# A change to a kernel

A Trainium2 kernel in raw Bass. Each change is traced through the code before it is run; then its result is given, and at the end why.

## The inputs

From the reference program:

~~~python
D_MODEL = 1024
BATCH = 1
SEQ = 256
DEPTH = 2
GRID_W = 64
CTX_LEN = 256
N_MIXERS = 3
HEAD_DIM = 64
ROPE_BASE = 10000.0
ROPE_PAIRS_PER_AXIS = HEAD_DIM // 4
Q_BLOCK = 128
NORM_EPS = 1e-6
NEG_INF = -1e30
DIFF_HEADS = D_MODEL // (2 * HEAD_DIM)
NA_HEADS = D_MODEL // HEAD_DIM
NA_KH_MAX = 8
NA_KW = 16
SWA_HEADS = D_MODEL // HEAD_DIM
SWA_KV_HEADS = SWA_HEADS // 4
SWA_WINDOW = 128
D_FF = 2816
CONV_W = 3
N_LAYERS_A = (DEPTH + N_MIXERS - 1) // N_MIXERS
N_LAYERS_B = (DEPTH + N_MIXERS - 2) // N_MIXERS
N_LAYERS_C = (DEPTH + N_MIXERS - 3) // N_MIXERS
N_BRANCH = 4
BRANCH_WIDTH = D_MODEL // N_BRANCH
NSA_HEADS = BRANCH_WIDTH // HEAD_DIM
NSA_CMP_LEN = 32
NSA_CMP_STRIDE = 16
NSA_CMP_HIDDEN = 2 * HEAD_DIM
NSA_SEL_LEN = 64
NSA_N_SEL = 16
NSA_WINDOW = 512
NSA_FORCE_BONUS = 1.0e4
POOL_WINDOWS = (2, 4, 8, 16)
POOL_GROUP = BRANCH_WIDTH // len(POOL_WINDOWS)
CONV_WIDTH = 3
FOX_HEADS = BRANCH_WIDTH // HEAD_DIM
ROPE_THETA = 500000.0
ROPE_DIM = HEAD_DIM // 4
def setup_inputs(seed=0):
    out = dict(first_inputs(seed))
    for name, value in second_inputs(seed + 1).items():
        if name != "x":
            out[name + "_2"] = value
    return out
def setup_inputs(seed=0):
    import zlib
    import numpy as np
    out = dict(_drawn_inputs(seed))
    spreads = {}
    factors = {'cmp_pos_2': 4.752, 'cmp_b1_2': 23.454, 'cmp_b2_2': 8.0}
    for name, (base, spread) in spreads.items():
        noise = np.random.default_rng([zlib.crc32(name.encode()), seed]).standard_normal(out[name].shape)
        drawn = base * np.exp(spread * noise) if base else spread * noise
        out[name] = __import__('jax').numpy.asarray(drawn.astype(out[name].dtype))
    for name, factor in factors.items():
        out[name] = (out[name] * factor).astype(out[name].dtype)
    return out
~~~

## The kernel

This version passes the check below. Parts that the changes do not touch are left out, as marked.

~~~python
from contextlib import ExitStack
import concourse.bass as bass
import numpy as np
from concourse import mybir
F32 = mybir.dt.float32
F32R = mybir.dt.float32r
U32 = mybir.dt.uint32
ALU = mybir.AluOpType
ACT = mybir.ActivationFunctionType
AX = mybir.AxisListType.X
P = 128
D = 1024
DT = 8
FF = 2816
FT = 22
HALF_FT = 11
# ... lines 17 to 43 left out
def small_plan():
    at, n = {}, 0
# ... lines 46 to 49 left out
    ):
        at[name] = n
        n += w
    return at, n
SM, NSM = small_plan()
def const_plan():
    at, n = {}, 0
# ... lines 57 to 59 left out
    ):
        at[name] = n
        n += w
    return at, n
CO, NCO = const_plan()
LATE = {"c2": 0, "s2": 256, "causal": 512, "icnt": 640, "cb2v": 1152, "poolw": 1280, "w2": 1792}
NLATE = 2304
def constants():
# ... lines 68 to 72 left out
    def put(name, a):
        a = np.asarray(a, np.float32)
        to, at = (late, LATE) if name in LATE else (c, CO)
        to[:, at[name]:at[name] + a.shape[1]] = a
# ... lines 77 to 107 left out
    rows = [[on * at_row(1), on * (at_row(0) - at_row(1)), on * (at_row(2) + at_row(3))]
            for on in (1.0 * (p % 64 < 32), 1.0 * (p % 64 >= 32))]
# ... lines 110 to 115 stand in the diff
        keys.append(key)
        every.append(pool_every)
        if run:
            runs.append(key)
    def add_ada(b, k):
        add(("ada", b, k), run=False)
    def run_ada(b, k):
        runs.append(("ada", b, k))
    late_ada = iter(range(DT))
    for i in range(8):
        add(("qkv", 0, i), 1 if i < 3 else 2)
        for _ in range((0, 0, 0, 2, 2, 2, 1, 1)[i]):
            k = next(late_ada)
            add_ada(1, k)
            run_ada(1, k)
    for i in range(4):
        add(("qkv", 0, 8 + i), 1)
    for k in range(DT):
        add_ada(2, k)
        run_ada(2, k)
# ... lines 136 to 160 stand in the diff
        add(("wo", 1, i), 1000)
    for j in range(FT):
        add(("up", 1, j), 1000)
# ... lines 164 to 184 left out
    return keys, every, runs
MERGE_ORDER = (1, 2, 0, 3)
KEYS, POOL_EVERY, RUNS = unit_orders()
UNIT_OF = {k: n for n, k in enumerate(KEYS)}
NU = len(KEYS)
def unit_shape(key):
    kind, l = key[0], key[1]
    if kind == "ada":
# ... lines 193 to 202 left out
def unit_products(key):
# ... lines 204 to 206 left out
    if kind == "qkv":
        return 1 if l == 1 and key[2] < 4 else 2
    if kind in ("wo", "up"):
        return 2 if l == 0 else 1
    return 1
SHAPE = [unit_shape(k) for k in KEYS]
# ... lines 213 to 217 left out
def product(key, j=0):
    return GEMM_BEFORE[key] + j + 1
def product_end(v):
    return GEMM_BEFORE[KEYS[v]] + unit_products(KEYS[v])
SPLIT_UNITS = [v for v, k_ in enumerate(KEYS) if k_[0] != "ada"]
SPLIT_AT = {v: u for u, v in enumerate(SPLIT_UNITS)}
def lo_plan():
    on_pool = [[KEYS[v] == ("wo", 0, 0), v in SPLIT_AT and SPLIT_AT[v] % POOL_EVERY[v] == 0] for v in range(NU)]
    count = {False: 0, True: 0}
    value = []
    for v in range(NU):
        if v not in SPLIT_AT:
# ... lines 230 to 261 left out
def split_base(n):
    return DT * sum(SPLIT_HALVES[:SPLIT_NORMS.index(n)])
def bass_two_block_decoder(nc, wstream, first, small, consts, late, rpb, xin, out):
    ctx = ExitStack()
    with ctx:
# ... lines 267 to 278 left out
        TMP = sb("TMP", [P, 10, 512])
# ... lines 280 to 284 left out
        STAT = sb("STAT", [P, 12, 20])
# ... lines 286 to 288 left out
        ONES = sb("ONES", [P, 2])
# ... lines 290 to 325 left out
        bank += [ctx.enter_context(nc.psum_tensor(f"ps{i}", [P, 512], F32))[:, :] for i in range(4, 8)]
        NB, AB = bank[6], bank[7]
# ... lines 328 to 335 left out
        IDENT = const_at("ident", 0, 128)
        ONE, MHALF = ONES[:, 0:1], ONES[:, 1:2]
# ... lines 338 to 353 left out
        ada_row, ada_fin, ada_par, amod = (sem(n) for n in ("ada_row", "ada_fin", "ada_par", "amod"))
# ... lines 355 to 362 left out
        mix_v, mix_p, o_sq, o_ms, o_rs, o_norm, o_tr, o_hi, o_lo = (
            sem(n) for n in ("mix_v", "mix_p", "o_sq", "o_ms", "o_rs", "o_norm", "o_tr", "o_hi", "o_lo"))
# ... lines 365 to 378 left out
        def load_unit(e, v):
            size = SHAPE[v][0] * SHAPE[v][1]
            if v >= 3 and v - 3 not in SPLIT_AT:
                e.wait_ge(gemm, product(KEYS[v - 3]))
# ... lines 383 to 388 left out
        def split_hi(e, u):
            if u >= len(SPLIT_UNITS):
                return
            v = SPLIT_UNITS[u]
            e.wait_ge(d_raw[v % 3], 16 * (v // 3 + 1))
            if u >= 3:
                e.wait_ge(gemm, product_end(SPLIT_UNITS[u - 3]))
            for h in range(2):
                a, z = cut(v, h)
                e.activation(WH[:, u % 3, a:z], RAW[:, v % 3, a:z], ACT.Copy).then_inc(w_hi, 1)
        def split_lo(e, u, pool):
            if u >= len(SPLIT_UNITS):
                return
            v = SPLIT_UNITS[u]
            for h in range(2):
                if LO_ON_POOL[v][h] == pool:
                    a, z = cut(v, h)
                    e.wait_ge(w_hi, 2 * u + h + 1)
                    e.tensor_tensor(WL[:, u % 3, a:z], RAW[:, v % 3, a:z], WH[:, u % 3, a:z].bitcast(F32),
                                    ALU.subtract).then_inc(w_lo_p if pool else w_lo_v, 1)
# ... lines 409 to 422 left out
        def pe_ada(e, b, k):
            v = UNIT_OF["ada", b, k]
            if k == 0 and b == 1:
                e.wait_ge(f_par, DT)
            elif k == 0:
                e.wait_ge(ada_par, b - 1)
            e.wait_ge(d_raw[v % 3], 16 * (v // 3 + 1))
            for j in range(4):
                mm = e.matmul(AB[32 * j:32 * j + 32, :], CB[:, k, :], RAW[:, v % 3, 512 * j:512 * j + 512],
                              start=k == 0, stop=k == DT - 1)
            mm.then_inc(gemm, 1)
        def act_ada_row(e, b):
            e.wait_ge(gemm, product(("ada", b, DT - 1)))
            if b >= 2:
                e.wait_ge(ada_fin, b - 1)
            e.activation(TMP[:, 9, :], AB[:, :], ACT.Copy).then_inc(ada_row, 1)
        def pe_ada_turn(e, b):
            e.wait_ge(ada_row, b)
            for q in range(4):
                mm = e.transpose(AB[:, q * P:q * P + P], TMP[:, 9, q * P:q * P + P], IDENT)
            mm.then_inc(ada_fin, 1)
        def dve_ada(e, b):
            l, t = b // 3, 16 * (b % 3)
            bias = small_at("adab", 48 * l + t, 16).rearrange("p (j q) -> p j q", j=4).unsqueeze(3)
            e.wait_ge(ada_fin, b)
            e.tensor_tensor(ADA[:, l, t:t + 16, :].rearrange("p (j q) v -> p j q v", j=4),
                            AB[:, :].rearrange("p (q j s) -> p j q s", q=4, j=4)[:, :, :, 0:2],
                            bias.to_broadcast([P, 4, 4, 2]), ALU.add).then_inc(ada_par, 1)
        def dve_gain(e, l, which):
            p = 1 if which == 0 else 4
            g = small_at("nmix" if which == 0 else "nffn", 8 * l, 8).unsqueeze(2).to_broadcast([P, 8, 2])
            e.wait_ge(ada_par, ada_done(l, p))
# ... lines 455 to 471 left out
        def act_first_row(e, j):
# ... lines 473 to 475 left out
            e.activation(TMP[:, 9, 0:256], AB[:, 0:256], ACT.Copy).then_inc(f_row, 1)
# ... lines 477 to 528 left out
        def pe_sums(e, n, m):
            if m == PRESUM[n] - 1:
                t = sum_tile(n)
                e.wait_ge(sq_acc, presums_before(n) + PRESUM[n] - 1)
            elif m < PRESUM[n]:
                return
            else:
                t = sq_tile(n, m)
                wait_square(e, n, m)
            first = m <= max(PRESUM[n] - 1, 0)
            width = 2 if n == 5 else 1
            for q in range(NORM_T[n] // P):
                mm = e.matmul(NB[:, width * q:width * q + width], t[:, q * P:q * P + P], GSQ[:, m, :] if n == 5 else ONE,
                              start=first and q == 0, stop=m == DT - 1, skip_group_check=True)
            mm.then_inc(sq_sum, 1)
# ... lines 544 to 571 left out
        def pe_rs_rows(e, n):
# ... lines 573 to 575 left out
            for q in range(rs_columns(n)):
                mm = e.matmul(NB[:, q * P:q * P + P], RS[:, q:q + 1].to_broadcast([P, P]), IDENT, start=True, stop=True)
# ... lines 578 to 586 left out
        def dve_scale(e, n, m):
# ... lines 588 to 594 left out
            if m >= 3:
                lo, at = (n_lo_p, (m - 3) // 2) if (m - 3) % 2 else (n_lo_v, (m - 3) // 2)
                e.wait_ge(lo, base // 2 + at * H + H)
# ... lines 598 to 600 left out
        def act_norm(e, n, m, free):
# ... lines 602 to 606 left out
            elif m == 0 and n < 4:
                e.wait_ge(ada_par, ada_done(n // 2, 0 if n % 2 == 0 else 3))
# ... lines 609 to 651 left out
        def pe_wide(e, key, outs, T, xh, xl, wait_x, abreast=False):
# ... lines 653 to 685 left out
        def nothing(k):
# ... lines 687 to 695 left out
        def pe_qkv(e, l):
            n = 2 * l
            late_ada = iter(range(DT))
            for u, i in enumerate(QKV_ORDER[l]):
                b = qk_slot(u)
                if l == 0 and u < 3:
# ... lines 702 to 707 stand in the diff
                else:
                    pe_wide(e, ("qkv", l, i), [bank[b][:, :], bank[b + 1][:, :]], 512, NH, NL, wait_x, u == 0)
                if l == 0:
                    for _ in range((0, 0, 0, 2, 2, 2, 1, 1)[i]):
                        pe_ada(e, 1, next(late_ada))
            for i in range(4):
                b = qk_slot(8 + i)
                if l == 0 and i == 1:
                    pe_ada_turn(e, 1)
# ... lines 717 to 720 left out
                pe_tall(e, ("qkv", l, 8 + i), [bank[b], bank[b + 1]], 256, nothing)
        def act_qkv(e, l):
            for u, i in enumerate(QKV_ORDER[l]):
                key = ("qkv", l, i)
                split_hi(e, ahead(key))
# ... lines 726 to 730 left out
                else:
                    for j in range(2):
                        m = 2 * (i % 4) + j
                        o = bank[b + j]
                        e.wait_ge(gemm, product(key, j))
# ... lines 736 to 742 stand in the diff
                        if n >= 4:
                            e.wait_ge(rot_v, 3 * (n - 4) + 1)
                            e.wait_ge(rot_c, n - 3)
# ... lines 746 to 751 stand in the diff
                for q in range(2):
# ... lines 753 to 759 stand in the diff
                split_lo(e, ahead(("qkv", l, i)), False)
                dst = Q[0] if i < 4 else K[0]
                for j in range(2 if l == 0 else 0):
# ... lines 763 to 768 left out
                    e.wait_ge(rot_v, 3 * n + 1)
                    e.tensor_tensor(s, s, const_at("s1", 0, 256), ALU.mult).then_inc(rot_v, 1)
# ... lines 771 to 779 stand in the diff
                split_lo(e, ahead(("qkv", l, i)), True)
                dst = Q[0] if i < 4 else K[0]
# ... lines 782 to 784 left out
                    e.tensor_tensor(dst[:, m, 0:256], TMP[:, n % 4, 0:256], const_at("c1", 0, 256),
                                    ALU.mult).then_inc(rot_c, 1)
# ... lines 787 to 793 stand in the diff
            qt = QT[j % 4]
            k0 = 0 if qt < 2 else 256
            return j // 4, qt, k0, 512 - k0
        def each_step(n, oldest, jobs):
            return [(age, n - age) for age in range(oldest, -1, -1) if 0 <= n - age < jobs]
        DIFF_STEPS = 43
        POOL_MIX = [j for j in range(32) if QT[j % 4] == 1 or QT[j % 4] == 3 and j % 8 == 7]
        def wait_mix(e, j):
            p = sum(1 for x in POOL_MIX if x <= j)
            if j in POOL_MIX:
# ... lines 804 to 822 stand in the diff
                            e.wait_ge(att_o, j - 1)
                        o = bank[5 + j % 2][:, 0:P]
# ... lines 825 to 828 left out
                    if age == 4:
# ... lines 830 to 832 left out
                        for k in range(nk // P):
                            mm = e.transpose(bank[4][:, k * P:k * P + P], PP[:, j % 4, k * P:k * P + P], IDENT)
                        mm.then_inc(att_tr, 1)
                    if age == 0:
# ... lines 837 to 847 left out
                if n < DT:
                    pe_ada(e, 2, n)
                if n == 9:
                    pe_ada_turn(e, 2)
        def act_diff(e):
            e.wait_ge(rot_c, 16)
            for n in range(DIFF_STEPS):
                for age, j in each_step(n, 11, 32):
                    h, qt, k0, nk = diff_job(j)
                    if age == 11 and qt == 3:
                        e.wait_ge(o_tr, h + 1)
                        if h == 0:
                            e.wait_ge(gemm, product(("qkv", 0, 11), 1))
                            e.wait_ge(lam_v, 7)
                        e.activation(NH[:, h, :], AB[:, :], ACT.Copy, scale=LAMV[:, 1:2]).then_inc(o_hi, 1)
                    if age == 7:
# ... lines 864 to 866 left out
                        e.activation(JUNK[:, :], TMP[:, 7 + h % 2, qt * P:qt * P + P], ACT.Square,
                                     accum_out=STAT[:, 8 + h % 2, qt:qt + 1]).then_inc(o_sq, 1)
                    if age == 4:
# ... lines 870 to 873 left out
                    if age == 1:
# ... lines 875 to 879 left out
                        for i in range(2):
                            e.activation(PP[:, j % 4 if i == 0 else 4 + j % 3, 0:nk], bank[2 * (j % 2) + i][:, 0:nk],
                                         ACT.Exp, bias=STAT[:, j % 8, i:i + 1],
                                         accum_out=STAT[:, j % 8, 2 + i:3 + i]).then_inc(att_exp, 1)
                if n == 8:
                    act_ada_row(e, 2)
                if n in (34, 36):
                    split_hi(e, SPLIT_AT[UNIT_OF["wo", 0, (n - 34) // 2]])
        def dve_diff(e):
            for n in range(DIFF_STEPS):
                for age, j in each_step(n, 11, 32)[::-1]:
                    h, qt, k0, nk = diff_job(j)
                    S = lambda a, z: STAT[:, j % 8, a:z]
                    T = lambda a, z: STAT[:, 8 + h % 2, a:z]
                    if age == 1:
# ... lines 895 to 897 left out
                    if age == 3:
# ... lines 899 to 907 left out
                    if age == 6:
                        e.wait_ge(att_pv, j + 1)
                        if j % 4 == 0 and h >= 2:
                            e.wait_ge(o_tr, h - 1)
                        e.tensor_scalar(TMP[:, 7 + h % 2, qt * P:qt * P + P], bank[5 + j % 2][:, 0:P],
                                        S(4, 5), None, ALU.mult).then_inc(att_o, 1)
                    if age == 8 and qt == 3:
                        e.wait_ge(o_sq, 4 * h + 4)
                        e.tensor_scalar(T(8, 12), T(0, 4), 1.0 / P, EPS, ALU.mult, ALU.add).then_inc(o_ms, 1)
                    if age == 11 and qt == 3:
                        e.wait_ge(o_hi, h + 1)
                        e.scalar_tensor_tensor(out=NL[:, h, :], in0=AB[:, :], scalar=LAMV[:, 1:2],
                                               in1=NH[:, h, :].bitcast(F32), op0=ALU.mult,
                                               op1=ALU.subtract).then_inc(o_lo, 1)
                if n == 9:
                    dve_ada(e, 2)
                if n == 36:
                    split_lo(e, SPLIT_AT[UNIT_OF["wo", 0, 1]], False)
        def pool_diff(e):
            for n in range(DIFF_STEPS):
                for age, j in each_step(n, 11, 32):
                    h, qt, k0, nk = diff_job(j)
                    if age == 3 and j in POOL_MIX:
                        p0, p1 = PP[:, j % 4, 0:nk], PP[:, 4 + j % 3, 0:nk]
                        e.wait_ge(att_r, 2 * j + 2)
                        e.tensor_tensor(p1, p1, STAT[:, j % 8, 6:7].to_broadcast([P, nk]), ALU.mult).then_inc(mix_p, 1)
                        e.wait_ge(mix_p, 2 * POOL_MIX.index(j) + 1)
                        e.tensor_tensor(p0, p0, p1, ALU.add).then_inc(mix_p, 1)
                    if age == 8 and qt == 3:
                        e.wait_ge(o_ms, h + 1)
                        e.tensor_tensor(STAT[:, 8 + h % 2, 16:20], STAT[:, 8 + h % 2, 8:12], MHALF.to_broadcast([P, 4]),
                                        ALU.pow).then_inc(o_rs, 1)
                    if age == 9 and qt == 3:
                        e.wait_ge(o_rs, h + 1)
                        o4 = TMP[:, 7 + h % 2, :].rearrange("p (q w) -> p q w", q=4)
                        e.tensor_tensor(o4, o4, STAT[:, 8 + h % 2, 16:20].unsqueeze(2).to_broadcast([P, 4, P]),
                                        ALU.mult).then_inc(o_norm, 1)
                if n == 34:
                    split_lo(e, SPLIT_AT[UNIT_OF["wo", 0, 0]], True)
        QK1, EXP1, R1, PV1, PT1, TR1, MAX1, SC1, OL1 = 64, 64, 64, 32, 32, 32, 32, 24, 8
# ... lines 948 to 951 left out
            return (PA if p % 4 < 2 else TMP)[:, 2 * (p % 2) + e2, :]
        def na_pt(p, e2):
# ... lines 954 to 960 stand in the diff
                base = 64 + ((r * 16 + 4 * ch) * 4) * 31 + 15 - 63
                src = bass.AP(rpb.tensor, base, [[1, 64], [31, 16], [1, 64]])
                p0 = 64 * (r % 2)
                e.dma_start(BR[p0:p0 + 64, r // 2, :, :], src).then_inc(d_bias, 16)
        def pool_bias(e, ch, qt):
            rev = bass.AP(BR[:, :, :, :].tensor, 1024 * qt + 63, [[2048, P], [64, 16], [-1, 64]])
            e.wait_ge(d_bias, 64 * (ch + 1))
            if ch >= 2:
                e.wait_ge(att_mask, 8 * (ch - 1))
            e.tensor_tensor(BI[:, ch % 2, qt, :, :], rev, const_at("mna", 0, 64).unsqueeze(1).to_broadcast([P, 16, 64]),
                            ALU.add).then_inc(bias_sb, 1)
        def pe_na(e):
            for n in range(NA_STEPS):
                p = n - 4
                if 0 <= p < 16:
                    for e2 in range(2):
# ... lines 977 to 979 left out
                        for k in range(4):
                            c = slice(k * P, k * P + P)
                            mm = e.transpose(bank[4 + e2][:, c], na_p(p, e2)[:, c], IDENT)
                        mm.then_inc(att_tr, 1)
                p = n - 5
                if 0 <= p < 16:
                    m, qt = na_pair(p)
                    e.wait_ge(att_pt, PT1 + 2 * p + 2)
                    if p >= 2:
                        e.wait_ge(o_lo, OL1 + p - 1)
# ... lines 990 to 996 left out
                if p < 16:
# ... lines 998 to 1003 left out
                    for e2 in range(2):
                        ps = slice(64 * e2, 64 * e2 + 64)
                        e.matmul(bank[2 * (p % 2) + e2][:, :], Q[1][ps, m, qt * P:qt * P + P], K[1][ps, m, :], start=True,
# ... lines 1007 to 1014 stand in the diff
                        e.wait_ge(att_tr, TR1 + 2 * p + e2 + 1)
# ... lines 1016 to 1019 left out
                if 0 <= p < 16:
                    m, qt = na_pair(p)
                    e.wait_ge(att_pv, PV1 + p + 1)
                    if p == 0:
                        e.wait_ge(gemm, product(("qkv", 1, 11), 1))
                    e.activation(NH[:, m, qt * P:qt * P + P], na_out(p), ACT.Copy).then_inc(o_hi, 1)
                p = n - 1
                if 0 <= p < 16:
                    if p >= 4:
                        e.wait_ge(att_tr, TR1 + 2 * p - 6)
                    for e2 in range(2):
                        e.wait_ge(att_max, MAX1 + 2 * p + e2 + 1)
                        e.activation(na_p(p, e2), bank[2 * (p % 2) + e2][:, :], ACT.Exp, bias=STAT[:, p % 8, e2:e2 + 1],
                                     accum_out=STAT[:, p % 8, 2 + e2:3 + e2]).then_inc(att_exp, 1)
        def dve_na(e):
            for n in range(NA_STEPS):
                p = n - 1
                if 0 <= p < 16:
                    m, qt = na_pair(p)
                    ch = m // 2
                    e.wait_ge(bias_sb, 2 * ch + 2)
                    for e2 in range(2):
                        b, r = bank[2 * (p % 2) + e2], 4 * ((2 * m + e2) % 4)
                        bias = BI[:, ch % 2, qt, r:r + 4, :].rearrange("p r c -> p (r c)")
# ... lines 1044 to 1046 left out
                        e.tensor_reduce(STAT[:, p % 8, e2:e2 + 1], b[:, :], AX, ALU.max, negate=True).then_inc(att_max, 1)
                p = n - 2
                if 0 <= p < 16:
                    e.wait_ge(att_exp, EXP1 + 2 * p + 2)
                    e.reciprocal(STAT[:, p % 8, 4:6], STAT[:, p % 8, 2:4]).then_inc(att_r, 1)
                p = n - 6
                if 0 <= p < 16:
                    m, qt = na_pair(p)
# ... lines 1055 to 1060 stand in the diff
                if 0 <= p < 16:
                    e.wait_ge(att_r, R1 + p + 1)
                    for e2 in range(2):
                        e.tensor_tensor(na_p(p, e2), na_p(p, e2), STAT[:, p % 8, 4 + e2:5 + e2].to_broadcast([P, 512]),
# ... lines 1065 to 1074 stand in the diff
                        e.wait_ge(x_res, x_ready(1, 1))
                    pe_wide(e, ("wo", l, i), [bank[b][:, :], bank[b + 1][:, :]], 512, NH, NL, wait_x, i == 0)
                else:
                    pe_wide(e, ("wo", l, i), [bank[i][:, 0:256], bank[i][:, 256:512]], 256, NH, NL, wait_x)
# ... lines 1079 to 1086 stand in the diff
                split_hi(e, ahead(("wo", l, i)))
                act_square(e, n, 2 * i)
# ... lines 1089 to 1094 left out
        def dve_wo(e, l):
            T = 512 if l == 0 else 256
            for i in range(4):
                split_lo(e, ahead(("wo", l, i)), False)
                if i == 0:
                    e.wait_ge(ada_par, ada_done(l, 2))
                for j in range(2):
                    if l == 0:
                        e.wait_ge(gemm, product(("wo", l, i), j))
                        dve_residual(e, l, 2, 2 * i + j, T, bank[qk_slot(i) + j])
                    else:
                        e.wait_ge(gemm, product(("wo", l, i)))
# ... lines 1107 to 1111 left out
        def pool_wo(e, l):
            for i in range(4):
                split_lo(e, ahead(("wo", l, i)), True)
                pool_presum_pair(e, 1 + 2 * l, i)
        def up_banks(l, jj):
            if l == 0:
                b = 2 * (jj % 3)
                return [bank[b], bank[b + 1]]
            return [bank[jj % 6][:, 0:256], bank[jj % 6][:, 256:512]]
# ... lines 1121 to 1126 left out
        def pe_ffn(e, l):
            T, ring = (512, 3) if l == 0 else (256, 6)
            for c, js in chunks(l):
                for jj, j in enumerate(js):
                    U = 22 * l + j
                    if jj >= ring:
                        e.wait_ge(up_tap, 4 * (U - ring) + 4)
                    elif c == 1:
                        e.wait_ge(x_res, 16 + 4 * jj + 8)
# ... lines 1136 to 1150 stand in the diff
            T, nj, U0 = (512, HALF_FT, HALF_FT * c) if l == 0 else (256, FT, 22)
# ... lines 1152 to 1159 stand in the diff
                        e.wait_ge(g_pair, 4)
                if m >= 6:
                    if l == 1:
                        e.wait_ge(x_res, x_ready(5, m - 6))
                    elif c == 1:
# ... lines 1165 to 1167 left out
                for half in range(nj // HALF_FT):
# ... lines 1169 to 1174 left out
                        mm = mm3(e, down_bank(m)[:, 0:T], wh[:, k, :], wl[:, k, :], HH[l][:, kk, :], HL[l][:, kk, :],
                                 kk == 0, kk == nj - 1)
# ... lines 1177 to 1184 stand in the diff
            e.wait_ge(up_tap, 4 * U + 4)
            e.activation(ag, ag, ACT.Silu).then_inc(up_silu, 1)
            if l == 0:
# ... lines 1188 to 1190 left out
                e.activation(HH[0][:, jj, :], acc_tile(l, U, 0), ACT.Copy).then_inc(h_hi, 1)
        def act_ffn(e, l):
            for c, js in chunks(l):
                for jj, j in enumerate(js):
                    U, key = 22 * l + j, ("up", l, j)
                    split_hi(e, ahead(key))
                    if jj:
                        act_gate(e, l, U - 1)
                    for s in range(2):
                        col = 44 * l + j + FT * s
                        e.wait_ge(gemm, product(key, s) if l == 0 else product(key))
                        if U >= 3:
                            e.wait_ge(h_lo, U - 2)
# ... lines 1204 to 1211 stand in the diff
                        split_hi(e, ahead(("down", l, c if l == 0 else half, m)))
                    if (l, c) != (0, 0):
                        act_square(e, 2 + 3 * l, m)
                if l == 0 and c == 0:
                    act_ada_row(e, 4)
# ... lines 1217 to 1223 left out
        def dve_ffn(e, l):
            T = 512 if l == 0 else 256
            for c, js in chunks(l):
                for jj, j in enumerate(js):
                    U, key = 22 * l + j, ("up", l, j)
                    split_lo(e, ahead(key), False)
                    if jj:
                        dve_gate(e, l, U - 1)
                    for s in range(2):
                        o3 = up_banks(l, jj)[s][:, :].rearrange("p (n w) -> p n w", n=T // 256)
# ... lines 1234 to 1241 left out
                    if l == 0 and jj == (9 if c == 0 else 1):
                        dve_ada(e, 3 + c)
                dve_gate(e, l, 22 * l + js[-1])
                for m in range(DT):
# ... lines 1246 to 1253 stand in the diff
                    dve_residual(e, l, 5, m, T, down_bank(m))
        def pool_gate(e, l, U):
            jj = U % HALF_FT if l == 0 else U - 22
            e.wait_ge(h_hi, U + 1)
            e.tensor_tensor(HL[l][:, jj, :], acc_tile(l, U, 0), HH[l][:, jj, :].bitcast(F32),
                            ALU.subtract).then_inc(h_lo, 1)
        def pool_ffn(e, l):
            for c, js in chunks(l):
                for jj, j in enumerate(js):
                    split_lo(e, ahead(("up", l, j)), True)
                    if jj:
                        pool_gate(e, l, 22 * l + j - 1)
                pool_gate(e, l, 22 * l + js[-1])
                for m in range(DT):
                    for half in range(1 if l == 0 else 2):
                        split_lo(e, ahead(("down", l, c if l == 0 else half, m)), True)
# ... lines 1270 to 1313 left out
        def pe_proj(e, l, name):
            pe_ring_free(e, l, name)
            wait_x = (lambda k: pe_wait_norm(e, 5 + l, k)) if name == "kc" else nothing
# ... lines 1317 to 1321 left out
        def act_prep(e, l, name):
            split_hi(e, ahead(unit_key(l, name)))
            e.wait_ge(gemm, product(unit_key(l, name)))
        def lo_prep(e, l, name, pool):
            split_lo(e, ahead(unit_key(l, name)), pool)
# ... lines 1327 to 1345 left out
        def pe_head(e, l):
# ... lines 1347 to 1349 left out
            for q in range(2):
                mm = e.transpose(bank[3][:, q * P:q * P + P], LF[:, q, :], IDENT)
            mm.then_inc(fx_tr, 1)
            pe_proj(e, l, "vf")
        def act_head(e, l):
# ... lines 1355 to 1367 left out
            e.activation(ez, az, ACT.Exp, scale=-1.0).then_inc(fx_a, 1)
# ... lines 1369 to 1380 left out
        def dve_head(e, l):
# ... lines 1382 to 1386 left out
            for kind in range(2):
                for par in range(2):
                    ps = slice(64 * par, 64 * par + 64)
                    src = bass.AP(KC[:, :, :].tensor, 64 * par * 512 + kind * 256 + par, [[512, 64], [2, 16], [16, 15]])
                    at = SM["cpos"] + (2 * l + kind) * 16
                    dst = FLT[ps, kind, :].rearrange("p (a n) -> p a n", a=16)[:, :, 0:15]
                    e.tensor_tensor(dst, src, SMALL[ps, at:at + 16].unsqueeze(2).to_broadcast([64, 16, 15]),
# ... lines 1394 to 1489 left out
        def dve_compress_down(e, l):
            kc, ks, c = TMP[:, 2, 0:16], TMP[:, 2, 16:32], 14 * l
# ... lines 1492 to 1495 left out
            e.stream_shuffle(ks, kc, HOP2).then_inc(cmp_v, 1)
            e.tensor_tensor(KCT, kc, const_at("cmpc", 0, 16), ALU.mult).then_inc(cmp_v, 1)
            e.wait_ge(cmp_v, c + 7)
            e.tensor_tensor(ks, ks, const_at("cmps", 0, 16), ALU.mult).then_inc(cmp_v, 1)
            e.wait_ge(cmp_v, c + 9)
            e.tensor_tensor(KCT, KCT, ks, ALU.add).then_inc(cmp_v, 1)
            for h in range(4):
                ps = slice(32 * h, 32 * h + 15)
                at = LATE["cb2v"] + 64 * l
                e.scalar_tensor_tensor(out=VCB[ps, 64 * h:64 * h + 64], in0=bank[7][ps, 384:448], scalar=0.5,
                                       in1=LATEC[ps, at:at + 64], op0=ALU.mult, op1=ALU.add).then_inc(cmp_v, 1)
# ... lines 1507 to 1575 left out
        def act_causal_exp(e, l, i):
# ... lines 1577 to 1580 left out
            for g in range(4 // per):
                e.wait_ge(att_max, MAX_BASE + g0 + g + 1)
                for a in range(per):
                    h = HEADS[g * per + a]
                    e.activation(TMP[:, p_tiles(qt)[g], a * nk:a * nk + nk],
                                 causal_banks(qt)[g][:, a * nk:a * nk + nk], ACT.Exp, bias=STAT[:, i, h:h + 1],
                                 accum_out=STAT[:, i, 4 + h:5 + h]).then_inc(att_exp, 1)
# ... lines 1588 to 1686 left out
        def act_cmp_soft(e, l, qt):
            e15 = cmp_e(qt).rearrange("p (h n) -> p h n", h=4)[:, :, 0:15]
            e.wait_ge(cs_v, 8 * (2 * l + qt) + 4)
            e.activation(e15, e15, ACT.Exp).then_inc(cs_exp, 1)
        def pe_cmp_turn(e, l, qt):
            e.wait_ge(cs_v, 8 * (2 * l + qt) + 8)
            e.wait_ge(att_pt, TR_BASE + 11 * l + 9)
            e.transpose(bank[6 + qt][:, 0:P], cmp_e(qt), IDENT).then_inc(att_tr, 1)
# ... lines 1695 to 1711 left out
        GATE_ORDER = (1, 2, 0, 3)
# ... lines 1713 to 1716 left out
        def act_gates(e, l, i):
            at = GATE_ORDER.index(i)
# ... lines 1719 to 1722 left out
            if at >= 2:
                e.wait_ge(g_v, 4 * l + at - 1)
            e.activation(gate_tile(i), ring_bank(f"g{i}")[:, :], ACT.Tanh, scale=0.5).then_inc(g_tanh, 1)
        def dve_gates(e, l, i):
            at = GATE_ORDER.index(i)
            lo_prep(e, l, f"g{i}", False)
            e.wait_ge(g_tanh, 4 * l + at + 1)
# ... lines 1730 to 1734 left out
        def dve_gated(e, l, n, src, zf):
            e.wait_ge(g_v, 4 * l + GATE_ORDER.index(n) + 1)
# ... lines 1737 to 1926 left out
        def pe_out(e, l):
# ... lines 1928 to 1932 left out
            for i in range(4):
# ... lines 1934 to 1938 left out
                pe_wide(e, ("out", l, i), [b[:, 0:256], b[:, 256:512]], 256, NH, NL, wait_x if i == 0 else nothing)
# ... lines 1940 to 2149 left out
        def pe_piece(e, u, k):
            v, wh, wl = weights(("qkv", 0, u))
# ... lines 2152 to 2158 left out
        def pe_start(e):
            e.wait_ge(c_zero, 2)
            for m in range(DT):
                pe_sums(e, 0, m)
# ... lines 2163 to 2172 left out
        def act_start(e):
# ... lines 2174 to 2180 left out
            e.activation(LAMV[:, 4:6], LAMV[:, 2:4], ACT.Exp).then_inc(lam_exp, 1)
            split_hi(e, 0)
            for j in range(DT):
                act_first_row(e, j)
                act_norm(e, 0, j, 0)
                if j in (1, 3):
                    split_hi(e, (j + 1) // 2)
        def dve_start(e):
# ... lines 2189 to 2201 left out
            split_lo(e, 0, False)
            for j in range(DT):
# ... lines 2204 to 2207 left out
                if j in (1, 3):
                    split_lo(e, (j + 1) // 2, False)
# ... lines 2210 to 2214 left out
        def pool_start(e):
            pool_rsqrt(e, 0)
            split_lo(e, 0, True)
            pool_norm_lo(e, 0, 1)
            split_lo(e, 1, True)
            pool_norm_lo(e, 0, 3)
            split_lo(e, 2, True)
            pool_norm_lo(e, 0, 5)
            pool_norm_lo(e, 0, 7)
        NORM_FREE = {0: 0, 1: product(("wo", 0, 3), 1), 2: product(("up", 0, 21), 1), 3: product(("wo", 1, 3)),
                     5: product(("up", 1, 21)), 6: product(("out", 0, 3))}
# ... lines 2226 to 2240 left out
        def _(e):
# ... lines 2242 to 2245 left out
            for v, js in enumerate(((0, 1), (2, 3), (4, 5, 6, 7))):
                load_unit(e, v)
                for j in js:
# ... lines 2249 to 2254 stand in the diff
            e.wait_ge(d_out, 16 * DT)
        @block.scalar
        def _(e):
# ... lines 2258 to 2260 left out
            act_wo(e, 0)
            act_finish(e, 1)
# ... lines 2263 to 2269 stand in the diff
            e.wait_ge(att_mask, 32)
            e.wait_ge(bias_sb, 8)
# ... lines 2272 to 2348 left out
def pack_weights(v):
    w = np.zeros((len(KEYS), P, UNIT), np.float32)
# ... lines 2351 to 2353 left out
    for n, key in enumerate(KEYS):
        kind, l = key[0], key[1]
        if kind == "ada":
            b, k = key[1:]
            put(n, v["ada_w"][b // 3, P * k:P * k + P, 2048 * (b % 3):2048 * (b % 3) + 2048], 1)
        elif kind == "qkv":
            put(n, v["a_wqkv" if l == 0 else "b_wqkv"][0, :, 256 * key[2]:256 * key[2] + 256], 8)
        elif kind == "wo":
            put(n, v["a_wo" if l == 0 else "b_wo"][0, :, 256 * key[2]:256 * key[2] + 256], 8)
        elif kind == "up":
# ... lines 2364 to 2366 left out
        elif kind == "down":
            _, _, c, m = key
            put(n, v["ffn_down"][l, 1408 * c:1408 * c + 1408, P * m:P * m + P], 11)
        elif kind == "in":
# ... lines 2371 to 2375 left out
        elif kind == "cmp":
            put(n, v["cmp_w1_2"][l, key[2]], 16)
        elif kind == "br":
            put(n, v["w_branch_2"][l, key[2]], 2)
        elif kind == "out":
# ... lines 2381 to 2385 left out
def pack_small(v, late):
    s = np.zeros((P, NSM), np.float32)
    def put(name, a, off=0):
        to, at = (late, LATE) if name in LATE else (s, SM)
        to[:a.shape[0], at[name] + off:at[name] + off + a.shape[1]] = a
# ... lines 2391 to 2424 left out
def layout(inputs):
    v = {k: np.asarray(a) for k, a in inputs.items()}
# ... lines 2427 to 2438 left out
def kernel(**inputs):
# ... lines 2440 to 2443 left out
    args = [nc.dram_tensor(n, a.shape, F32, kind="ExternalInput").ap() for n, a in arrays.items()]
# ... lines 2445 to 2449 left out
~~~

## The check

Each version is built for the chip and then run in the instruction-level simulator with its race detector on. The run must end, and the outputs must be finite and agree with the reference within bounds. A version can fail by a data race, a semaphore race, a deadlock, NaN or inf, wrong values, a read of memory that it has not written, or a refusal by the build. The simulator fills memory that was never written with NaN and refuses most reads of bytes that still belong to an earlier tile. The race detector takes semaphore waits and drains, with what follows from them, as order. Queue order serves between TensorE's matmuls and transposes, except in the row-tile case below; on another engine it does not order a compute instruction's write after an earlier compute instruction's read, whatever the distance. It also counts as data races, when nothing orders them, two engines on one PSUM bank and 32-partition quadrant, reads included; two matmuls from different row tiles of one tiling mode into one bank and quadrant; and two Pool instructions in which different Q7 cores both read or both write the same 16 partitions, the cores being counted from each operand's start partition. A wait on an engine's compute instruction covers its earlier compute instructions. Most reads of SBUF or PSUM bytes last written under another tensor's name are refused, padding included.

## Change 1, to the kernel above

~~~diff
--- before.py
+++ after.py
@@ -110,6 +110,8 @@
     rows.append([-at_row(3), at_row(3) - at_row(2), at_row(0) + at_row(1)])
     put("rows", np.stack(sum(rows, []), 1))
     return c, late
+UP_ADA = {("up", 0, 0): (0, 1, 2, 3, 4), ("up", 0, 1): (5,), ("up", 0, 2): (6,), ("up", 0, 3): (7,)}
+QKV_ADA = {("qkv", 1, 4): (0, 1, 2, 3, 4), ("qkv", 1, 5): (5,), ("qkv", 1, 6): (6,), ("qkv", 1, 7): (7,)}
 def unit_orders():
     keys, every, runs = [], [], []
     def add(key, pool_every=1, run=True):
@@ -136,25 +138,27 @@
     for i in range(4):
         add(("wo", 0, i), 1000 if i else 1)
     for j in range(HALF_FT):
-        if j < DT:
-            run_ada(3, j)
         add(("up", 0, j), 2)
-        if j < DT:
-            add_ada(3, j)
+        if j == 1:
+            for k in range(DT):
+                add_ada(3, k)
     for m in range(DT):
         run_ada(4, m)
         add(("down", 0, 0, m), 2)
         add_ada(4, m)
     for j in range(HALF_FT):
-        if 2 <= j < 2 + DT:
-            run_ada(5, j - 2)
         add(("up", 0, HALF_FT + j), 2)
-        if 2 <= j < 2 + DT:
-            add_ada(5, j - 2)
     for m in range(DT):
         add(("down", 0, 1, m), 2)
     for i in (4, 5, 6, 7, 0, 1, 2, 3):
         add(("qkv", 1, i), 1000)
+        if i == 5:
+            for k in range(DT):
+                add_ada(5, k)
+    for name, at, b in (("up", UP_ADA, 3), ("qkv", QKV_ADA, 5)):
+        for key, ks in at.items():
+            r = runs.index(key)
+            runs[r:r] = [("ada", b, k) for k in ks]
     for i in range(8, 12):
         add(("qkv", 1, i), 1)
     for i in range(4):
@@ -702,6 +706,12 @@
                     continue
                 if u >= 3:
                     e.wait_ge(qk_sb, qk_outputs_before(l, u - 2))
+                if l == 1:
+                    for k in QKV_ADA.get(("qkv", 1, i), ()):
+                        if k > 2:
+                            pe_ada(e, 5, k)
+                    if u == 6:
+                        pe_ada_turn(e, 5)
                 wait_x = (lambda k: pe_wait_norm(e, n, k)) if u == 0 else nothing
                 if l == 1 and i < 4:
                     pe_wide(e, ("qkv", l, i), [bank[b][:, 0:256], bank[b][:, 256:512]], 256, NH, NL, wait_x)
@@ -736,7 +746,7 @@
                         if l == 1:
                             e.activation(dst[:, m, :], o[:, :], ACT.Copy, scale=scale).then_inc(qk_sb, 1)
                             if (u, j) == (3, 1):
-                                act_load_bias(e, 1)
+                                load_bias(e, 1)
                             continue
                         n = 2 * u + j
                         e.activation(dst[:, m, 256:512], o[:, 256:512], ACT.Copy, scale=scale).then_inc(qk_sb, 1)
@@ -746,6 +756,8 @@
                         e.activation(TMP[:, n % 4, 0:256], o[:, 0:256], ACT.Copy, scale=scale).then_inc(qk_sb, 1)
                 if l == 0 and i == 7:
                     act_ada_row(e, 1)
+                if l == 1 and u == 4:
+                    act_ada_row(e, 5)
             for i in range(4):
                 key = ("qkv", l, 8 + i)
                 b = qk_slot(8 + i)
@@ -753,7 +765,9 @@
                     e.wait_ge(gemm, product(key, q))
                     e.activation(V[l][:, 2 * q:2 * q + 2, 256 * i:256 * i + 256], pair(bank[b + q]),
                                  ACT.Copy).then_inc(v_sb, 1)
-                if l or i == 0:
+                if l == 1 and i == 2:
+                    e.activation(STAT[:, 11, 16:17], ONE, ACT.Exp)
+                if i < 3 if l else i == 0:
                     split_hi(e, ahead(key))
         def dve_qkv(e, l):
             for u, i in enumerate(QKV_ORDER[l]):
@@ -771,9 +785,8 @@
                     e.wait_ge(rot_v, 3 * n + 2)
                     e.wait_ge(rot_c, n + 1)
                     e.tensor_tensor(dst[:, m, 0:256], dst[:, m, 0:256], s, ALU.add).then_inc(rot_v, 1)
-            if l == 0:
-                dve_ada(e, 1)
-            for i in range(4 if l else 1):
+            dve_ada(e, 1 if l == 0 else 5)
+            for i in range(3 if l else 1):
                 split_lo(e, ahead(("qkv", l, 8 + i)), False)
         def pool_qkv(e, l):
             for u, i in enumerate(QKV_ORDER[l]):
@@ -787,7 +800,7 @@
             if l == 1:
                 pool_bias(e, 1, 0)
                 pool_bias(e, 1, 1)
-            for i in range(4 if l else 1):
+            for i in range(3 if l else 1):
                 split_lo(e, ahead(("qkv", l, 8 + i)), True)
         QT = (0, 2, 1, 3)
         def diff_job(j):
@@ -804,19 +817,21 @@
                 e.wait_ge(mix_p, 2 * p)
             else:
                 e.wait_ge(mix_v, j + 1 - p)
+        def pe_out_turn(e, h):
+            e.wait_ge(o_norm, h + 1)
+            if h == 0:
+                e.wait_ge(ada_par, 2)
+            else:
+                e.wait_ge(o_lo, h)
+            for q in range(4):
+                mm = e.transpose(AB[:, q * P:q * P + P], TMP[:, 7 + h % 2, q * P:q * P + P], IDENT)
+            mm.then_inc(o_tr, 1)
         def pe_diff(e):
             for n in range(DIFF_STEPS):
                 for age, j in each_step(n, 10, 32):
                     h, qt, k0, nk = diff_job(j)
-                    if age == 10 and qt == 3:
-                        e.wait_ge(o_norm, h + 1)
-                        if h == 0:
-                            e.wait_ge(ada_par, 2)
-                        else:
-                            e.wait_ge(o_lo, h)
-                        for q in range(4):
-                            mm = e.transpose(AB[:, q * P:q * P + P], TMP[:, 7 + h % 2, q * P:q * P + P], IDENT)
-                        mm.then_inc(o_tr, 1)
+                    if age == 10 and qt == 3 and h < 7:
+                        pe_out_turn(e, h)
                     if age == 5:
                         e.wait_ge(att_pt, j + 1)
                         if j >= 2:
@@ -954,7 +969,7 @@
             return TMP[:, 4 + 2 * (p % 2) + e2, :]
         def na_out(p):
             return bank[6 + p % 2][:, 0:P]
-        def act_load_bias(e, ch):
+        def load_bias(e, ch):
             if ch:
                 e.wait_ge(bias_sb, 2 * ch)
             for r in range(4):
@@ -1007,8 +1022,8 @@
                                  stop=True).then_inc(att_qk, 1)
         def act_na(e):
             for n in range(NA_STEPS):
-                if n in (4, 8):
-                    act_load_bias(e, 2 if n == 4 else 3)
+                if n == 17:
+                    split_hi(e, SPLIT_AT[UNIT_OF["wo", 1, 1]])
                 p = n - 4
                 if 0 <= p < 16:
                     for e2 in range(2):
@@ -1055,6 +1070,8 @@
                     c = slice(qt * P, qt * P + P)
                     e.wait_ge(o_hi, OL1 + p + 1)
                     e.tensor_tensor(NL[:, m, c], na_out(p), NH[:, m, c].bitcast(F32), ALU.subtract).then_inc(o_lo, 1)
+                if n == 18:
+                    split_lo(e, SPLIT_AT[UNIT_OF["wo", 1, 1]], False)
         def pool_na(e):
             for n in range(NA_STEPS):
                 p = n - 2
@@ -1065,10 +1082,16 @@
                                         ALU.mult).then_inc(mix_p, 1)
                 if n in (4, 5, 8, 9):
                     pool_bias(e, 2 if n < 8 else 3, n % 4)
+        def pe_wait_heads(e, k):
+            if k == 5:
+                pe_out_turn(e, 7)
+            e.wait_ge(o_lo, k + 1)
+        def pe_wait_pairs(e, k):
+            e.wait_ge(o_lo, OL1 + 2 * k + 2)
         def pe_wo(e, l):
             T, n = (512, 1) if l == 0 else (256, 3)
             for i in range(4):
-                wait_x = (lambda k: e.wait_ge(o_lo, k + 1 if l == 0 else OL1 + 2 * k + 2)) if i == 0 else nothing
+                wait_x = (lambda k: (pe_wait_pairs if l else pe_wait_heads)(e, k)) if i == 0 else nothing
                 if l == 0:
                     b = qk_slot(i)
                     if i == 3:
@@ -1079,8 +1102,14 @@
                 for m in range(2 * i - 2, 2 * i):
                     if m >= 0:
                         pe_sums(e, n, m)
+            if l == 0:
+                pe_ada(e, 3, 0)
             pe_sums(e, n, 6)
+            if l == 0:
+                pe_ada(e, 3, 1)
             pe_sums(e, n, 7)
+            if l == 0:
+                pe_ada(e, 3, 2)
         def act_wo(e, l):
             n = 1 + 2 * l
             for i in range(4):
@@ -1136,15 +1165,13 @@
                     wait_x = (lambda k: pe_wait_norm(e, 1 + 2 * l, k)) if j == 0 else nothing
                     outs = [b[:, :] for b in up_banks(l, jj)]
                     if l == 0 and c == 0:
-                        if jj < DT:
-                            pe_ada(e, 3, jj)
+                        for k in UP_ADA.get(("up", 0, jj), ()):
+                            if k > 2:
+                                pe_ada(e, 3, k)
                         if jj == 9:
                             pe_ada_turn(e, 3)
-                    if l == 0 and c == 1:
-                        if jj == 1:
-                            pe_ada_turn(e, 4)
-                        if 2 <= jj < 2 + DT:
-                            pe_ada(e, 5, jj - 2)
+                    if l == 0 and c == 1 and jj == 1:
+                        pe_ada_turn(e, 4)
                     pe_wide(e, ("up", l, j), outs, T, NH, NL, wait_x, j == 0 and l == 0)
                 pe_down(e, l, c)
         def pe_down(e, l, c):
@@ -1152,8 +1179,6 @@
             for m in range(DT):
                 if l == 0 and c == 0:
                     pe_ada(e, 4, m)
-                if l == 0 and c == 1 and m == 1:
-                    pe_ada_turn(e, 5)
                 if m == 0:
                     e.wait_ge(up_tap, 4 * (U0 + nj - (3 if l == 0 else 6)) + 4)
                     if l == 1:
@@ -1177,8 +1202,13 @@
                     mm.then_inc(gemm, 1)
                 if (l, c) != (0, 0) and m:
                     pe_sums(e, 2 + 3 * l, m - 1)
-            if (l, c) != (0, 0):
-                pe_sums(e, 2 + 3 * l, DT - 1)
+            if (l, c) == (0, 1):
+                pe_ada(e, 5, 0)
+                pe_sums(e, 2, DT - 1)
+                pe_ada(e, 5, 1)
+                pe_ada(e, 5, 2)
+            elif l == 1:
+                pe_sums(e, 5, DT - 1)
         def act_gate(e, l, U):
             jj = U % HALF_FT if l == 0 else U - 22
             ag = acc_tile(l, U, 1)
@@ -1204,8 +1234,8 @@
                         e.activation(acc_tile(l, U, s), up_banks(l, jj)[s][:, :], ACT.Identity,
                                      scale=small_at("fconv", (3 * l + 1) * 44 + j + FT * s),
                                      bias=small_at("fconvb", col)).then_inc(up_aff, 1)
-                    if l == 0 and jj == (8 if c == 0 else 10):
-                        act_ada_row(e, 3 if c == 0 else 5)
+                    if l == 0 and c == 0 and jj == 8:
+                        act_ada_row(e, 3)
                 act_gate(e, l, 22 * l + js[-1])
                 for m in range(DT):
                     for half in range(1 if l == 0 else 2):
@@ -1246,8 +1276,6 @@
                     for half in range(1 if l == 0 else 2):
                         key = ("down", l, c if l == 0 else half, m)
                         split_lo(e, ahead(key), False)
-                    if l == 0 and c == 1 and m == 1:
-                        dve_ada(e, 5)
                     if m == 0:
                         e.wait_ge(ada_par, ada_done(l, 5))
                     e.wait_ge(gemm, product(key))
@@ -2249,6 +2277,9 @@
                     load_first(e, j)
             for v in range(3, NU):
                 load_unit(e, v)
+                if KEYS[v] == ("up", 1, 0):
+                    load_bias(e, 2)
+                    load_bias(e, 3)
             for m in range(DT):
                 e.wait_ge(x_res, X_BASE[8] + m + 1)
                 e.dma_start(out[:, m, :], X[:, m, 0:256]).then_inc(d_out, 16)
@@ -2263,7 +2294,7 @@
             act_ffn(e, 0)
             act_finish(e, 2)
             e.wait_ge(gemm, product(("down", 0, 1, 7)))
-            act_load_bias(e, 0)
+            load_bias(e, 0)
             act_qkv(e, 1)
             act_na(e)
             e.wait_ge(att_pv, PV1 + 16)
~~~

### Trace

**Step 1. Inventory, in the diff's order.**
- `UP_ADA`, `QKV_ADA`: new tables of when the ada 3 and ada 5 units run.
- `unit_orders`: ada 3 loads after up(0,1), ada 5 after qkv(1,5). The run order, and so the `gemm` numbers, is rebuilt from the tables.
- `pe_qkv`: ada 5 k=3..7 on PE into AB (bank 7), and the turn at u=6.
- `act_qkv`: `load_bias` rename, `act_ada_row(e, 5)` after u=4 (TMP 9), a dummy Exp into `STAT[:, 11, 16:17]`, and the tail split only for i<3.
- `dve_qkv`, `pool_qkv`: `dve_ada(e, 5)`, with tail splits for three units.
- `pe_out_turn`: the transposes of head 7 move into wo(0,0) at k=5 (semaphores o_norm, o_lo, o_tr).
- `act_na`: bias loads 2 and 3 removed, `split_hi` of wo(1,1) at n=17.
- `dve_na`: `split_lo` of wo(1,1) at n=18.
- `pe_wo`, `pe_ffn`, `pe_down`, `act_ffn`, `dve_ffn`: ada 3 and ada 5 calls moved.
- Sync block: `load_bias(e, 2)` and `load_bias(e, 3)` after `load_unit` of up(1,0) (d_bias, bias_sb, BR).
- ACT block: rename for bias 0.

**Step 2. Ada 3 against the three RAW slots.** Let wo(0,3)=W. Then up0=W+1, up1=W+2, a0=W+3 ... a7=W+10, up2=W+11, up3=W+12, up4=W+13. a0 needs the split of wo(0,3), a1 that of up0, a2 that of up1. The explicit splits of wo(0,0) and wo(0,1) in `act_diff`, followed by four calls in `act_wo`, imply `ahead` is two units there, so these splits come at wo i=1, 2 and 3. a3 needs a0's product, a4 needs a1's, and a5 needs a2's. PE runs a0..a2 after wo(0,3), then a3 and a4 before up0, and a5 before up1. ACT at j=0 wants up2, whose slot needs a5's product. PE reaches a5 after up0 without needing DVE's taps, since `jj >= ring` starts at 3. At jj=3 PE waits `up_tap` of U=0, which belongs to iteration j=0. No cycle arises, and the PE order equals the run list 0..4, up0, 5, up1, 6, up2, 7, up3.

**Step 3. AB before ada(3,0).** The bank's last readers are ACT's `o_hi` and DVE's `o_lo` for head 7. PE waits `o_lo` 8 at k=7 of wo(0,0), and that DVE instruction waited `o_hi` 8. The overwrite is ordered.

**Step 4. Head 7's turn inside wo(0,0).** At k=5 PE waits `o_norm` 8 and `o_lo` 7, transposes into AB, and increments `o_tr` to 8. ACT's last diff step waits `o_tr` 8, while k=0..4 need only `o_lo` 1..5 and wo(0,0)'s split from n=34. Is head 7 transposed twice? With abreast set, `wait_x` should be called once per k, but the body of `pe_wide` is left out. Nothing printed shows a second call.

**Step 5. Ada 5.** Let down(0,1,7)=X. Then q4=X+1, q5=X+2, a0..a7=X+3..X+10, q6=X+11. ACT at u=0 wants q6, which needs a5's product. PE issues a5 at the start of u=1, needing only a2 done. At u=3 PE waits for the outputs of u=0, which ACT has made. `act_ada_row(e, 5)` follows u=4 and the turn is at u=6, when PE has only required outputs through u=3. This chain closes. `dve_ada(e, 5)` reads AB, which NA later overwrites as bank 7 for p=1. Its PV waits `att_pt`, downstream of later DVE instructions, so the read is covered. A call of `dve_gain(e, 1, 1)` before `dve_qkv` would block on `ada_par`, but its call site is left out.

**Step 6. Dummy Exp.** The cell is within `[P, 12, 20]`. ONE was set before PE's `c_zero` wait, and ACT has since waited on `gemm`. No printed line uses that cell otherwise.

**Step 7. The moved split of wo(1,1).** The tail of `act_qkv` now stops at i=2, which splits wo(1,0) with a lead of two. wo(1,1) is split at `act_na` n=17 and `dve_na` n=18. Its `POOL_EVERY` is 1000 and its index is not a multiple of that, so both low halves are DVE's. Each half is thus split exactly once. The RAW slot of wo(1,1), however, now stays occupied until DVE n=18.

**Step 8. Who waits for that slot?** Load order at the end of layer 1's mixer is wo(1,0), wo(1,1), wo(1,2), wo(1,3), up(1,0). With up(1,0)=v, v-3 is wo(1,1). Both use `RAW[:, v % 3]`. The `SPLIT_AT` branch of `load_unit` is left out, but the slot may be refilled only after both splits have read it. Otherwise a race would stand in its place, and the passing version's reuse of split slots relies on that same wait. So `load_unit(e, v)` for up(1,0) stands until `w_lo_v` counts the work of DVE n=18.

**Step 9. Where are biases 2 and 3 relative to it?** The sync block reads `load_unit(e, v)`, then `if KEYS[v] == ("up", 1, 0):` `load_bias(e, 2)`. The bias DMAs therefore follow the blocked load on the same in-order instruction stream. ACT issues only chunks 0 and 1, giving `d_bias` 64 and 128.

**Step 10. Does NA reach n=18 without bias 2?** At Pool n=4, `pool_bias(e, 2, 0)` waits `d_bias` for 64·3=192. With two chunks loaded it stays at 128, so `bias_sb` stays at 4. DVE at n=1 (p=0, ch=0) needs `bias_sb` 2, and at n=5 (p=4, m=2, ch=1) needs 4; both are met. At n=9, taking two query tiles per m, p=8 has m=4 and ch=2, so `e.wait_ge(bias_sb, 2 * ch + 2)` needs 6. DVE stops there, nine steps short of its split at n=18. ACT stops at its own n=9 on `att_max` for p=8, so its n=17 `split_hi` is also never reached.

The ring is: SP waits for wo(1,1)'s split; the split waits for DVE n=9; DVE waits for `bias_sb` 6; Pool waits for `d_bias` 192; that waits for SP. No arrival order breaks it. In the old code ACT issued bias 2 at n=4, outside the weight stream, and wo(1,1) was split at the end of qkv.

**Step 11. Remaining place: BR reuse.** `load_bias` for chunk 3 waits `bias_sb` 6, which orders the DMA after Pool's reads of chunk 2. That pair of lines would be sound if ever reached.

**Step 12. Weighing.** The ada moves, the head 7 turn and the AB handovers close on the printed waits. The cycle through up(1,0)'s load, wo(1,1)'s late split and bias chunk 2 holds on every schedule, and nothing printed fails before it. The forecast is a hang in the layer 1 neighbourhood attention at DVE step 9.

Verdict before the run: it deadlocks (chance of passing: 4 in 100).

### Result

The version deadlocked.

~~~text
DeadlockException: Deadlock detected!
simulate(): machine quiescent with 6 timeline(s) still parked — deadlock:
  Core 0: PE waits for PL, PL waits for SP, SP waits for DVE, DVE waits for ACT, ACT waits for PE.
  Core 0: PE is stuck at I-11458 (EventSemaphore, just before kernel.py:997): mix_p (Sem161) is 30 and must be >= 31. PL I-6510 (TensorTensor, kernel.py:1081) would add 1, but comes 2 instructions after I-6507, where PL is stuck; 25 more instructions would add to it.
  Core 0: PL is stuck at I-6507 (EventSemaphore, just before kernel.py:985): d_bias (Sem120) is 128 and must be >= 192. SP I-354 (DMACopy, kernel.py:979) would add 16, but comes 2 instructions after I-351, where SP is stuck; 7 more instructions would add to it.
  Core 0: SP is stuck at I-351 (EventSemaphore, just before kernel.py:390): w_lo_v (Sem122) is 100 and must be >= 101. DVE I-4733 (TensorTensor, kernel.py:411) would add 1, but comes 67 instructions after I-4608, where DVE is stuck; 163 more instructions would add to it.
  Core 0: DVE is stuck at I-4608 (TensorTensor, kernel.py:1072): o_hi (Sem167) is 9 and must be >= 10. ACT I-2033 (Activation, kernel.py:1040) would add 1, but comes 4 instructions after I-2027, where ACT is stuck; 14 more instructions would add to it.
  Core 0: ACT is stuck at I-2027 (EventSemaphore, just before kernel.py:1033): att_tr (Sem156) is 38 and must be >= 39. PE I-11462 (Matmult, kernel.py:997) would add 1, but comes 4 instructions after I-11458, where PE is stuck; 47 more instructions would add to it.
~~~

## Trying a fix

Steps 8 to 10 found this ring: SP's `w_lo_v` 101 is the late split of wo(1,1), and `d_bias` 128 is short of 192. It closes earlier than step 10 said: Pool's stop withholds `mix_p` 31, which PE needs. Issuing both biases after wo(1,3) keeps them on SP.

~~~diff
--- before.py
+++ after.py
@@ -2278,5 +2278,5 @@
             for v in range(3, NU):
                 load_unit(e, v)
-                if KEYS[v] == ("up", 1, 0):
+                if KEYS[v] == ("wo", 1, 3):
                     load_bias(e, 2)
                     load_bias(e, 3)
~~~

wo(1,3) reuses the slot of wo(1,0), split before neighbourhood attention, so bias 2 needs only `bias_sb` 4. Bias 3 holds SP until `bias_sb` 6, from Pool's n=5, well before the split at n=18 that up(1,0) needs anyway. The `bias_sb` waits still order each write of BR and its `d_bias` increments. The remaining risk is a fault after attention that the hang hid, such as in the late split or the left-out tail. Chance of passing: 87 in 100.

The patched version passed the check.

The run confirms that the ring is gone and that the late split of wo(1,1) hid no second fault; the patched version was not run on a chip. The patch cures the fault and gives up no part of the change: up(1,0) now loads behind bias 3, but it needs the later split at n=18 anyway. That wo(1,0) is split before the attention rests on the left-out `ahead`, as in step 7.

## Why change 1 failed

The deciding rule comes from the code and the message: a wait stops all that follows on its queue. Before the change, ACT issued biases 2 and 3 outside the weight stream, and wo(1,1) was split at the end of qkv. A chip would hang as well; the Trainium skill's page on debugging hangs names an unsatisfiable set of semaphore waits as a cause (not run).

The trace in hindsight. Steps 8 to 10 decided it. Step 10 is false in its details. "DVE stops there, nine steps short": DVE stops at n=7, p=1, eleven steps short of 18. "ACT stops at its own n=9 on `att_max`": ACT stops at n=7 on `att_tr`. "DVE waits for `bias_sb` 6" is not an edge of the ring. Step 12 repeats this with "at DVE step 9". Step 8 rested on the left-out `SPLIT_AT` branch; the message confirms the wait. Step 4 rested on the left-out `pe_wide`, and the guess about `dve_gain` in step 5 on an unseen call site; the patched version shows that neither fails the check.

To carry over. When a DMA moves onto an in-order queue behind slot-reusing loads, find what frees the slot of each load ahead of it, and check that none of this needs the moved DMA, directly or through other engines. Also follow what the starved engine does later on its queue, as that fixes where the others stop.
